# A change to a kernel

A Trainium2 kernel in Tile. Each change is traced through the code before it is run; then its result is given, and at the end why.

## The inputs

From the reference program:

~~~python
D_MODEL = 1024
BATCH = 1
SEQ = 512
DEPTH = 1
CTX_LEN = 256
GRID_W = 64
FOURIER_W = 512
FOURIER_GROUPS = 8
RWKV_W = D_MODEL - FOURIER_W
HEAD = 64
N_HEADS = RWKV_W // HEAD
N_DIR = 2
DECAY_RANK = 64
ICLR_RANK = 64
GATE_RANK = 128
D_FF = 2816
RWKV_PROJ_W = 3 * RWKV_W + N_DIR * DECAY_RANK + N_DIR * ICLR_RANK + GATE_RANK
PROJ_W = FOURIER_W + RWKV_PROJ_W
NORM_EPS = 1e-6
GN_EPS = 64e-5
KK_EPS = 1e-12
N_HEADS_2 = 8
HEAD_DIM = 64
D_ATT = N_HEADS_2 * HEAD_DIM
WIN_ROWS_MAX = 8
WIN_COLS = 16
D_CONV = 512
CONV_WIDTH = 31
N_GROUPS = 4
EXPERTS_PER_GROUP = 8
N_EXPERTS = N_GROUPS * EXPERTS_PER_GROUP
TOP_K_IN_GROUP = 2
D_EXPERT = 512
MOE_BLOCK = 128
NEG_INF = -1e30
Q0 = 0
K0 = Q0 + D_ATT
V0 = K0 + D_ATT
GLU0 = V0 + D_ATT
GA0 = GLU0 + 2 * D_CONV
GB0 = GA0 + D_MODEL
D_IN = GB0 + D_MODEL
_drawn_inputs = setup_inputs
def setup_inputs(seed=0):
    out = dict(first_inputs(seed))
    for name, value in second_inputs(seed + 1).items():
        if name != "x":
            out[name + "_2"] = value
    return out
def setup_inputs(seed=0):
    import zlib
    import numpy as np
    out = dict(_drawn_inputs(seed))
    spreads = {}
    factors = {'ctx': 3.136,
     'c_ctx': 5.579,
     'norm1_g': 2.714,
     'norm2_g': 3.098,
     'decay_w2': 8.0,
     'iclr_a2': 5.759,
     'k_k': 8.0,
     'k_a': 5.389,
     'gn_g': 8.0,
     'gn_b': 8.0,
     'fourier_g': 4.579,
     'ffn_conv_b': 6.745,
     'ctx_2': 3.907,
     'b_mod_2': 6.845,
     'norm_mix_2': 8.0,
     'rpb_2': 8.0,
     'conv_b_2': 8.0,
     'conv_ln_g_2': 8.0,
     'conv_ln_b_2': 8.0,
     'norm_ffn_2': 4.977,
     'b_router_group_2': 8.0,
     'b_router_expert_2': 8.0,
     'final_norm_2': 2.832}
    for name, (base, spread) in spreads.items():
        noise = np.random.default_rng([zlib.crc32(name.encode()), seed]).standard_normal(out[name].shape)
        drawn = base * np.exp(spread * noise) if base else spread * noise
        out[name] = jnp.asarray(drawn.astype(out[name].dtype))
    for name, factor in factors.items():
        out[name] = (out[name] * factor).astype(out[name].dtype)
    return out
~~~

## The kernel

This version passes the check below. Parts that the changes do not touch are left out, as marked.

~~~python
import math
from contextlib import ExitStack
import numpy as np
import concourse.bass as bass
import concourse.tile as tile
from concourse import mybir
from concourse._compat import with_exitstack
F32 = mybir.dt.float32
F32R = mybir.dt.float32r
BF16 = mybir.dt.bfloat16
I32 = mybir.dt.int32
AF = mybir.ActivationFunctionType
OP = mybir.AluOpType
AX = mybir.AxisListType
PSUM = bass.MemoryType.PSUM
ENG = mybir.EngineType
D = 1024
T = 512
TC = 256
# ... lines 20 to 45 left out
        st = (i < t) if d == 0 else (i > t)
# ... lines 47 to 51 left out
    same = lambda s: (i[:, None] // s) == (i[None, :] // s)
# ... lines 53 to 63 left out
def _dft():
    k = np.arange(64)
    ang = 2 * np.pi * ((k[:, None] * k[None, :]) % 64) / 64
    C, S = np.cos(ang), np.sin(ang)
    cs = np.zeros((128, 4, 128))
    for g in range(2):
        gs = slice(64 * g, 64 * g + 64)
# ... lines 71 to 81 left out
    for var, J in enumerate((0, 1, 3)):
# ... lines 83 to 88 left out
    row = lambda a: np.tile(np.asarray(a, np.float32)[None, :], (128, 1))
# ... lines 90 to 114 left out
    taps = lambda w: np.concatenate([_cols(r) for r in np.asarray(w).reshape(-1, np.asarray(w).shape[-1])], axis=1)
# ... lines 116 to 123 left out
_VEC_N = dict(c=8, c_ctx=8, c_2=8, c_ctx_2=8, ada_b=48, b_mod_2=48, norm1_g=8, norm2_g=8, final_g=8, norm_mix_2=8,
              norm_ffn_2=8, final_norm_2=8, decay_w0=8, iclr_a0=8, k_k=4, k_a=4, r_k=4, gn_g=4, gn_b=4, fourier_g=4,
              ffn_conv_b=44, conv_b_2=4, conv_ln_g_2=4, conv_ln_b_2=4, rwkv_conv_w=36, ffn_conv_w=396, conv_w_2=124)
# ... lines 127 to 136 left out
def tile_kernel(ctx, tc, I, out, dump=None, stop=99):
    nc = tc.nc
    pe, dve, act, pool, sp = nc.tensor, nc.vector, nc.scalar, nc.gpsimd, nc.sync
    dump = dump or (lambda n, a: None)
    cst = ctx.enter_context(tc.tile_pool(name="cst", bufs=1))
    ps = ctx.enter_context(tc.tile_pool(name="ps", bufs=1, space=PSUM))
    opened = {}
    def opn(name, side=None):
        p = tc.tile_pool(name=name, bufs=1, side=side, reuse_waits="tile")
        opened[name] = p
        return p.__enter__()
    def cls(*names):
        for n in names or list(opened)[::-1]:
            opened.pop(n).__exit__(None, None, None)
    def bank(tag, bufs, shape=(128, 512)):
        return ps.tile(list(shape), F32, tag=tag, bufs=bufs, name=tag)
    RIGHT = "right"
# ... lines 154 to 160 left out
    def V(n, i=None):
        o, w = _VEC_OFF[n]
        return VT[:, o:o + w] if i is None else VT[:, o + i:o + i + 1]
    ident = C("ident")
    ones32 = cst.tile([128, 32], F32, name="ones32")
    pool.memset(ones32, 1.0)
    sum32 = cst.tile([128, 32], F32, name="sum32")
    pool.memset(sum32, 1.0 / 32)
    bias_c = cst.tile([128, 4], F32, name="bias_c")
# ... lines 170 to 174 left out
    xT = ctx.enter_context(tc.tile_pool(name="xp", bufs=1, reuse_waits="tile")).tile([128, 8, T], F32, name="xT")
    xk = lambda k: xT[:, k, :]
    XIN = [2]
    def load_fm(pool_, src, ntok, dst):
        for tb in range(ntok // 128):
            xin = pool_.tile([128, D], F32, tag="xin", bufs=XIN[0], name="xin")
            sp.dma_start(xin, src[tb * 128:(tb + 1) * 128, :])
            for hf in range(2):
                p = bank("mm", 3)
                for k in range(4):
                    pe.transpose(p[:, k * 128:(k + 1) * 128], xin[:, (hf * 4 + k) * 128:(hf * 4 + k + 1) * 128], ident)
                dve.tensor_copy(dst[:, hf * 4:hf * 4 + 4, tb * 128:(tb + 1) * 128],
# ... lines 187 to 201 stand in the diff
        for j in range(nb):
            pe.matmul(pc[:, j:j + 1], s4[:, 128 * j:128 * j + 128], sum32[:, :1], start=True, stop=True)
        sr = pool_.tile([128, 2, 4], F32, tag="rs", bufs=2, name="rs")
        act.activation(sr[:, 0, :nb], pc[:, :nb], AF.Sqrt, scale=1.0 / dim, bias=bias_c[:, eps_col:eps_col + 1])
        dve.reciprocal(sr[:, 1, :nb], sr[:, 0, :nb])
        pb = bank(*tag)
        for j in range(nb):
            pe.matmul(pb[:, 128 * j:128 * j + 128], sr[:, 1, j:j + 1].to_broadcast([128, 128]), ident, start=True,
                      stop=True)
        return pb
    def head_sums(o, sq, nb):
        for b in range(nb):
            pe.matmul(o[:, b], sq[:, 128 * b:128 * b + 128], C("hind")[:, 0::16], start=True, stop=True)
    def head_bcast(o, rc, nb):
        for b in range(nb):
            for h in range(2):
                pe.matmul(o[64 * h:64 * h + 64, 128 * b:128 * b + 128], rc[:, b, h:h + 1].to_broadcast([128, 64]), ident,
                          start=True, stop=True, skip_group_check=True)
    def rsqrt_of(pool_, pk, nb, scale, eps_col):
        rc = pool_.tile([128, 2, nb, 2], F32, tag=f"rc{nb}", bufs=2, name="rc")
        act.activation(rc[:, 0], pk, AF.Sqrt, scale=scale, bias=bias_c[:, eps_col:eps_col + 1])
        dve.reciprocal(rc[:, 1], rc[:, 0])
        return rc[:, 1]
    def modulate(xk, scale, shift, hH, hL, eng):
        for k in range(8):
            act.activation(hH(k), xk(k), AF.Identity, scale=scale(k), bias=shift(k))
            dve.tensor_scalar(xk(k), xk(k), scale(k), shift(k), op0=OP.mult, op1=OP.add)
            eng(k).tensor_tensor(hL(k), xk(k), hH(k).bitcast(F32), op=OP.subtract)
    def normed(pool_, xk, yk, ntok, tag=("nrm", 1)):
# ... lines 231 to 244 stand in the diff
            self.have = {}
            self.parts, self.pbufs = pool_, 2
        def fetch(self, b):
            w = min(self.blk, self.src.shape[1] - b * self.blk)
            raw = self.pool.tile([128, self.kt, self.blk], F32, tag="wraw", bufs=self.bufs, name="wraw")
            self.last = self.eng.dma_start(raw[:, :, :w], self.src[:, b * self.blk:b * self.blk + w].rearrange(
                "(k p) n -> p k n", p=128))
            return raw
        def get(self, m):
            if m in self.have:
                return self.have[m]
            per = self.blk // 128
            if m // per not in self.have.setdefault("raw", {}):
                self.have["raw"] = {m // per: self.fetch(m // per)}
            raw = self.have["raw"][m // per][:, :, (m % per) * 128:(m % per) * 128 + 128]
            H = self.parts.tile([128, self.kt, 128], F32R, tag="wH", bufs=self.pbufs, name="wH")
            L = self.parts.tile([128, self.kt, 128], F32R, tag="wL", bufs=self.pbufs, name="wL")
            act.activation(H, raw, AF.Copy)
            pool.tensor_tensor(L, raw, H.bitcast(F32), op=OP.subtract)
            return H, L
    def dense(o, wHL, k0, k1, hH, hL, start=True, stop=True, off=0):
        H, L = wHL
        n = k1 - k0
        for i, k in enumerate(range(k0, k1)):
            st, en = start and i == 0, stop and i == n - 1
            pe.matmul(o, H[:, k, :], hH(k), start=st, stop=False)
            pe.matmul(o, H[:, k, :], hL(k), start=False, stop=False)
            pe.matmul(o, L[:, k, :], hH(k), start=False, stop=en)
# ... lines 273 to 278 left out
    def mods_parts(pool_, b, r, ncol, eng=sp):
        W, bias = ((I["ada_w"], "ada_b"), (I["w_mod_2"], "b_mod_2"))[b]
        nj, nq, o = ncol // 4, ncol // 512, ncol // 128 * r
        pm = bank("nrm", 1)
        for k in range(8):
            w = pool_.tile([128, ncol], F32, tag="wmod", bufs=4 if ncol > 1024 else 2, name="wmod")
            eng.dma_start(w, W[128 * k:128 * k + 128, ncol * r:ncol * r + ncol])
            for j in range(4):
                pe.matmul(pm[32 * j:32 * j + 32, :nj], silu_c[:, b, k, :], w[:, nj * j:nj * j + nj],
                          start=k == 0, stop=k == 7, skip_group_check=True)
            yield
        sm = pool_.tile([128, nj], F32, tag="smod", bufs=1, name="smod")
        act.activation(sm[:, :nj], pm[:, :nj], AF.Copy)
        yield
        pt = bank("nrm", 1)
        for q in range(nq):
            pe.transpose(pt[:, 128 * q:128 * q + 128], sm[:, 128 * q:128 * q + 128], ident)
        for v in range(2):
            dve.tensor_tensor(MOD[:, b, v, o:o + 4 * nq].rearrange("p (j q) -> p q j", q=nq),
                              pt[:, :128 * nq].rearrange("p (q j m) -> p q j m", q=nq, j=4)[:, :, :, v],
                              V(bias)[:, o:o + 4 * nq].rearrange("p (j q) -> p q j", q=nq), op=OP.add)
        yield
    def mods(*a):
        for _ in mods_parts(*a):
# ... lines 303 to 311 left out
    def mvec(b, v, which, k):
        i = ("sh1", "sc1", "g1", "sh2", "sc2", "g2").index(which) * 8 + k
        return MOD[:, b, v, i:i + 1]
    SCL = cst.tile([128, 2, 2, 2, 8], F32, name="SCL")
    def scales(b, v, which, g):
        i = 8 if which == 0 else 32
        dve.scalar_tensor_tensor(SCL[:, b, v, which], MOD[:, b, v, i:i + 8], 1.0, V(g), op0=OP.add, op1=OP.mult)
# ... lines 319 to 323 left out
    W2 = fx.tile([128, 512], F32, name="W2")
    A2 = fx.tile([128, 512], F32, name="A2")
    half = fx.tile([128, 2, 8], F32, name="half")
# ... lines 327 to 336 left out
    hH = inr.tile([128, 8, T], F32R, name="hH")
    hL = inr.tile([128, 8, T], F32R, name="hL")
    ph1 = opn("ph1")
    cH = ph1.tile([128, 8, TC], F32R, name="cH")
    cL = ph1.tile([128, 8, TC], F32R, name="cL")
    ip = opn("ph0")
    cT = ip.tile([128, 8, TC], F32, name="cT")
    xn = ip.tile([128, 8, T], F32, name="xn")
    kh, kl = (lambda k: hH[:, k, :]), (lambda k: hL[:, k, :])
    ck, cl = (lambda k: cH[:, k, :]), (lambda k: cL[:, k, :])
    XIN[0] = 6
    load_fm(ip, I["ctx"], TC, cT)
    load_fm(ip, I["x"], T, xT)
    XIN[0] = 2
# ... lines 351 to 353 left out
    ws = Stream(inr, I["w_in"], 8, 128)
    ws.pbufs = 1
    ws.have[8] = ws.get(8)
# ... lines 357 to 364 left out
    def split(dstH, dstL, src):
        act.activation(dstH, src, AF.Copy)
        dve.tensor_tensor(dstL, src, dstH.bitcast(F32), op=OP.subtract)
    def conv3(y, x, n, i):
        cw = lambda tap: V("rwkv_conv_w", tap * 12 + i)
        act.activation(y, x, AF.Copy, scale=cw(1))
# ... lines 371 to 374 left out
    NT = T + TC
    cls("ph0")
    ph2 = opn("ph2")
    ws.parts, ws.pbufs = ph2, 2
# ... lines 379 to 386 left out
        pc = bank("ch", 2)[:, :TC]
# ... lines 388 to 411 left out
    sums = [joint(m) for m in (8, 9)]
# ... lines 413 to 418 left out
    for i in range(4):
        for b0, nb in ((0, 2), (2, 4)):
            pb = bank("inv", 2)[:, :128 * nb]
# ... lines 422 to 436 left out
    ws.parts, ws.pbufs = inr, 1
    def late():
        jobs = iter(range(2, 6))
        for i, m in enumerate((0, 1, 2, 3, 4, 5, 6, 7, 18)):
# ... lines 441 to 450 left out
            raw = inr.tile([128, T], F32, tag="st", bufs=2, name="st")
# ... lines 452 to 455 left out
            st = inr.tile([128, T], F32, tag="st", bufs=2, name="st")
# ... lines 457 to 465 left out
    SEG = {}
# ... lines 467 to 480 left out
            sp.dma_start(bass.AP(tensor=t[:].tensor, offset=t[:].offset, ap=[[PITCH, 16], [512, 8], [1, 512]]), z)
            sp.dma_start(t[:, 4096:], z[:16, :64])
            l.append(t)
    def diag(t):
        a = t[:]
# ... lines 486 to 492 stand in the diff
        t0 = TC + 128 * ls if lat else 128 * (s if d == 0 else 1 - s)
        tk = slice(t0, t0 + 128)
        def seg(pool_, nm, src, o):
            t = pool_.tile([128, 4, 128], F32, tag=nm, bufs=PB, name=nm)
            sp.dma_start(t, src[:, :, o:o + 128])
            return t
        Ks, KKs = seg(rx, "Ks", k_sp, t0), seg(rx, "KKs", kk_sp, t0)
        Rs = seg(rq2, "Rs", r_sp, t0 - TC) if lat else None
        sg = rx.tile([128, 4, 2, 65], F32, tag="sg", bufs=PB, name="sg")
        av = rx.tile([128, 4, 128], F32, tag="av", bufs=PB, name="av")
        for src, w, col in ((TW, W2, 0), (AD, A2, 1)):
# ... lines 504 to 507 left out
            for p in range(4):
                x = pp[:, 128 * p:128 * p + 128]
                o = av[:, p, :] if col else sg[:, p, :, 1:]
                act.activation(o, x if col else x.rearrange("p (c t) -> p c t", c=2), AF.Tanh, scale=0.5,
                               bias=half[:, col, 4 * d + p:4 * d + p + 1])
# ... lines 513 to 522 left out
        act.activation(Ef, sg, AF.Exp, scale=-sgn)
        act.activation(Eb, sg, AF.Exp, scale=sgn, bias=bias_c[:, 3:4])
        yield
        PC = rq.tile([128, 4, 2, 1], F32, tag=f"PC{d}", bufs=3, name="PC")
# ... lines 527 to 530 left out
        ch = lambda a: a.rearrange("p a (c t) -> p a c t", c=2)
# ... lines 532 to 593 left out
    def base(d):
# ... lines 595 to 597 left out
        W = rx.tile([64, 16, 16], F32, tag="Wt", bufs=2, name="Wt")
# ... lines 599 to 662 left out
    def chain(d, j):
# ... lines 664 to 700 left out
        if s >= 2:
            lc = (t0 - TC) // 64 + c
            py = ps2[:, 1]
            for p in range(4):
                for hs in heads:
                    pe.matmul(py[hs, p, :], GV[hs, p, hs], AR[hs, p, c, 1, :], start=True, stop=False,
                              skip_group_check=True)
                for h, hs in enumerate(heads):
                    pe.matmul(py[hs, p, :], UV[:, p, hs], Ar[:, p, h, :], start=False, stop=True,
                              skip_group_check=True)
# ... lines 711 to 724 left out
    def fourier_tables():
        cs = fp.tile([128, 512], F32, name="cs")
# ... lines 727 to 764 left out
    def w_out(pool_, src0, HL, g):
        ws = Stream(pool_, I["w_out"][src0:src0 + 512, :], 4, 128, 1 if g is None else 2)
        ws.pbufs = ws.bufs
        H, L = HL
        pick = (lambda a: a) if g is None else (lambda a: part(a, g))
        for m in range(8):
            p = bank(*(("nrm", 1) if g is None else ("mm", 3)))
            p = p if g is None else p[:, :256]
            dense(p, ws.get(m), 0, 4, lambda k: pick(H[:, k, :]), lambda k: pick(L[:, k, :]))
            x = pick(xT[:, m, :])
            dve.scalar_tensor_tensor(x, like(p, x), mvec(0, 0, "g1", m), x, op0=OP.mult, op1=OP.add)
            yield
    def fourier_out():
# ... lines 778 to 784 stand in the diff
            split(FH[:, m, :], FL[:, m, :], fy[:, m, :])
        dump("YHf", fy)
        yield
        yield from w_out(fo, 0, (FH, FL), None)
    def fillers():
        for m in range(4):
            yield from fourier(m)
# ... lines 792 to 802 stand in the diff
            return a.rearrange("p (a t) -> p a t", a=4)[:, sl]
        return a.rearrange("p q (a t) -> p q a t", a=4)[:, :, sl]
    def readout(g):
        def load(src, nm):
            t = sub.tile([128, 4, 2, 128], F32, tag=nm, bufs=1, name=nm)
            sp.dma_start(t, part(src, g))
# ... lines 809 to 864 left out
    def output(g):
        yield from readout(g)
        yield from w_out(wo, 512, (RH, RL), g)
    for s in range(-1, 6):
# ... lines 869 to 873 left out
        if s == 1:
            for _ in pace[0]:
                pass
            cls("inr")
            rq2 = opn("chp2", "right")
            YE = rq2.tile([128, 4, 2, 128], F32, name="YE")
            fy = opn("fyp", "right").tile([128, 4, T], F32, name="fy")
            fp = opn("fou", "right")
            cs, tab = fourier_tables()
            pace[:] = [fillers(), 0.0, PACE]
        if s == 5:
            for _ in pace[0]:
                pass
            cls("fhl", "fyp", "chx")
# ... lines 888 to 894 stand in the diff
        even, odd = [], []
        if s >= 0:
            for d in range(2):
                even += [chain(d, 2 * s), levels(d, 2 * s + 1)]
                odd.append(chain(d, 2 * s + 1))
        if s < 5:
            for d in range(2):
                even.append(ahead(d, s + 1))
                odd.append(invert(d, s + 1))
        together(*even)
# ... lines 905 to 996 stand in the diff
    sp.dma_start(WR, I["w_router"])
    CB = mc.tile([128, 36], F32, name="CB")
    sp.dma_start(CB, I["b_router"])
    PS = mc.tile([128, 2, 8], F32, name="PS")
    RB16 = mc.tile([128, 2, 128], BF16, name="RB16")
    pool.dma_start(RB16.rearrange("p a n -> p (a n)"), I["rank"])
    def rc(n):
# ... lines 1004 to 1014 stand in the diff
            pt = bank("inv", 2)
            pe.transpose(pt[:8, :128], a, ident)
            st = mc.tile([8, 128], F32, tag="st8", bufs=1, name="st8")
            act.activation(st, pt[:8, :128], AF.Copy)
            sp.dma_start(md[v], st)
            sp.dma_start(PS[:, v], md[v].rearrange("j q -> (j q)").rearrange("(p k) -> p k", k=8))
        pc = bank("inv", 2)
        for k in range(8):
            pe.matmul(pc[:, :36], sh[:, k:k + 1].to_broadcast([128, 128]), WR[:, k, :], start=k == 0, stop=k == 7)
# ... lines 1024 to 1091 stand in the diff
        NM = tp.tile([128, 3, 32], F32, name="NM")
        sp.dma_start(NM, I["att_mask"])
        def conv(m):
            pa = bank("mm", 3)
            dense(pa, ws.get(12 + m), 0, 8, kh, kl)
            pg = bank("mm", 3)
            dense(pg, ws.get(16 + m), 0, 8, kh, kl)
            sg = tp.tile([128, T], F32, tag="sgl", bufs=1, name="sgl")
            act.activation(sg, pg, AF.Sigmoid)
            u = tp.tile([128, T + 30], F32, tag="u", bufs=2, name="u")
# ... lines 1102 to 1113 left out
        def attend(i, J, B8):
            var = (0, 1, 1, 2)[J]
            po = bank("ch", 2)[:, :128]
            w0 = (0, 8, 24, 32)[J]
            PT = []
            for h in range(2):
# ... lines 1120 to 1125 left out
                L = tp.tile([128, 256], F32, tag="Ls", bufs=2, name="Ls")
                dve.tensor_tensor(L, p[:, :256], B8[h][:, var].rearrange("p r c -> p (r c)"), op=OP.add)
                st = tp.tile([128, 8], F32, tag="st", bufs=4, name="st")
# ... lines 1129 to 1136 left out
                dve.tensor_scalar(P, P, st[:, 6:7], None, op0=OP.mult)
                pt = bank("inv", 2)
                for n in range(4):
                    pe.transpose(pt[:, 128 * n:128 * n + 128], P[:, 128 * n:128 * n + 128], ident)
                x = tp.tile([128, 4, 128], F32, tag="PT", bufs=2, name="PT")
                act.activation(x, pt.rearrange("p (n c) -> p n c", n=4), AF.Copy)
                PT.append(x)
            for n in range(4):
                for h in range(2):
                    hs = slice(64 * h, 64 * h + 64)
                    v = Vw[:, i, 2 * J + n, hs] if n < 2 else Vx[:, i, n - 2, hs]
# ... lines 1148 to 1153 stand in the diff
            for h in range(2):
                b = tp.tile([128, 3, 8, 32], F32, tag="B8", bufs=2, name="B8")
                for var, off in enumerate((16, 8, 0)):
                    pool.tensor_tensor(b[:, var], RB[:, 2 * i + h, :, off:off + 32],
                                       NM[:, var:var + 1, :].to_broadcast([128, 8, 32]), op=OP.add)
# ... lines 1159 to 1169 stand in the diff
        ATL = mp.tile([128, 4, T], F32R, name="ATL")
        CH = mp.tile([128, 4, T], F32R, name="CH")
        CL = mp.tile([128, 4, T], F32R, name="CL")
        for i in range(4):
            split(ATH[:, i, :], ATL[:, i, :], ATT[:, i, :])
        mean_w = mp.tile([128, 128], F32, name="mean_w")
        pool.memset(mean_w, 1.0 / 512)
        pm = bank("nrm", 1)
        for i in range(4):
            pe.matmul(pm, mean_w, CY[:, i, :], start=i == 0, stop=i == 3)
        for i in range(4):
            dve.tensor_tensor(CY[:, i, :], CY[:, i, :], pm, op=OP.subtract)
        pb = rstd_bcast(mp, lambda k: CY[:, k, :], 4, T, 512, 0)
# ... lines 1183 to 1187 left out
        with tc.tile_pool(name="mrw", bufs=1, reuse_waits="tile") as mw:
            wsb = Stream(mw, W2[:, 28 * 128:], 8, 128, bufs=2)
            wsa = Stream(mw, I["w_att_out_2"], 4, 128, bufs=2)
            wsc = Stream(mw, I["w_conv_out_2"], 4, 128, bufs=2)
            for m in range(8):
                p = bank("mm", 3)
                dense(p, wsb.get(m), 0, 8, kh, kl)
                gb = mw.tile([128, T], F32, tag="gb", bufs=2, name="gb")
                act.activation(gb, p, AF.Sigmoid)
                pa = bank("inv", 2)
                dense(pa, wsa.get(m), 0, 4, lambda k: ATH[:, k, :], lambda k: ATL[:, k, :])
                pc = bank("ch", 2)
                dense(pc, wsc.get(m), 0, 4, lambda k: CH[:, k, :], lambda k: CL[:, k, :])
# ... lines 1201 to 1209 stand in the diff
    GT = mo.tile([128, 2, 4], F32, name="GT")
    GTE = [mo.tile([128, 4, 32], F32R, name=f"GTE{i}") for i in range(2)]
    OV = mo.tile([128, 16], I32, name="OV")
    LG = mo.tile([128, 4, 36], F32, name="LG")
    mwp = opn("moew")
    WLOAD = {}
    def fetch(P):
        W = WLOAD[P] = {}
        def get(n, e, k, h):
            W[n, e % 2, h] = weight(I[n][e].rearrange("(p k) n -> p (k n)", k=k)[:, 2048 * h:2048 * h + 2048])
# ... lines 1220 to 1232 left out
    with tc.tile_pool(name="wow", bufs=1, side=RIGHT, reuse_waits="tile") as mw:
# ... lines 1234 to 1237 left out
        ws = Stream(mw, I["w_o_2"], 8, 128)
# ... lines 1239 to 1241 left out
        def after(m):
            x = xT[:, m, :]
            sq = mw.tile([128, T], F32, tag="sq", bufs=2, name="sq")
# ... lines 1245 to 1248 left out
            pt = bank("inv", 2)
# ... lines 1250 to 1252 left out
        for m in range(8):
# ... lines 1254 to 1257 left out
            with tc.issue_after(ws.last.ins):
                for _ in range(2 if m < 4 else 1):
                    next(fetching, None)
            dve.scalar_tensor_tensor(xT[:, m, :], p, mvec(1, 0, "g1", m), xT[:, m, :], op0=OP.mult, op1=OP.add)
# ... lines 1262 to 1264 left out
        s4 = mw.tile([128, T], F32, tag="sq", bufs=2, name="sq")
        act.activation(s4, psq, AF.Copy)
        pc = bank("inv", 2)
        for j in range(4):
            pe.matmul(pc[:, j:j + 1], s4[:, 128 * j:128 * j + 128], sum32[:, :1], start=True, stop=True)
        act.activation(RS[:, 0], pc[:, :4], AF.Sqrt, scale=1.0 / D, bias=bias_c[:, 0:1])
# ... lines 1271 to 1276 stand in the diff
        for j in range(4):
# ... lines 1278 to 1284 stand in the diff
        return
    ex = opn("ex", "right")
    rstd = RS[:, 1]
    SB = ex.tile([128, 2, T], F32, name="SB")
    SLO = ex.tile([128, 2, 4], F32, name="SLO")
    HT = [ex.tile([128, 4, 8, 128], F32R, name=f"HT{i}") for i in range(2)]
    rt = opn("rt", "right")
    def small(shape, nm, dt=F32):
        return rt.tile([128] + list(shape), dt, name=nm)
    def bl(a, n):
        return a[:, :, None].to_broadcast([128, a.shape[1], n])
# ... lines 1296 to 1304 left out
    ge, gs = small([4, 4], "ge"), small([4], "gs")
# ... lines 1306 to 1311 left out
        act.activation(t, x, AF.Identity, scale=rstd[:, tb:tb + 1])
# ... lines 1313 to 1321 left out
    exd, dn = small([4], "ex"), small([4], "dn")
# ... lines 1323 to 1367 left out
        dve.reduce_sum(gs, ge, axis=AX.X)
        dve.scalar_tensor_tensor(dn, exd, 1.0, gs, op0=OP.add, op1=OP.mult)
# ... lines 1370 to 1402 left out
        pg = bank("inv", 2)
# ... lines 1404 to 1421 left out
        py = [bank("ch", 2) for _ in range(2)]
# ... lines 1423 to 1428 left out
        H = e2p.tile([128, D], F32R, tag="YH", bufs=1, name="YH")
        L = e2p.tile([128, D], F32R, tag="YL", bufs=1, name="YL")
        for hf in range(2):
# ... lines 1432 to 1462 left out
    for P in range(NE // 2):
# ... lines 1464 to 1466 left out
        W = WLOAD.pop(P)
# ... lines 1468 to 1492 left out
    with tc.For_i(0, nblk, 1) as b:
        eb = nc.values_load(OV[0:1, bass.ds(b, 1)], engines=[ENG.SP], min_val=0, max_val=NE - 1)
        W = {}
# ... lines 1496 to 1499 left out
        pg = bank("nrm", 1)
# ... lines 1501 to 1511 left out
        for _ in dispatch(XT[0], S, 64):
# ... lines 1513 to 1525 left out
        sq = fn.tile([128, D], F32, tag="fsq", bufs=2, name="fsq")
        act.activation(sq, xr, AF.Square, accum_out=fs[:, 0:1])
# ... lines 1528 to 1568 left out
    I = {k: nc.dram_tensor("in_" + k, v.shape, mybir.dt.from_np(v.dtype), kind="ExternalInput").ap()
         for k, v in A.items()}
# ... lines 1571 to 1575 left out
~~~

## The check

Each version is built for the chip and then run in the instruction-level simulator with its race detector on. The run must end, and the outputs must be finite and agree with the reference within bounds. A version can fail by a data race, a semaphore race, a deadlock, NaN or inf, wrong values, a read of memory that it has not written, or a refusal by the build. The simulator fills memory that was never written with NaN and refuses most reads of bytes that still belong to an earlier tile. Tile gives a tile its slot at its first write; tiles of one tag take their slots in the order in which the code first writes them, while other ready work may be reordered; a deadlock over slots is found when the kernel is built.

## Change 1, to the kernel above

~~~diff
--- before.py
+++ after.py
@@ -187,15 +187,15 @@
                                 p.rearrange("p (k t) -> p k t", k=4))
     def like(a, b):
         return a if len(b.shape) == 2 else a.rearrange("p (a t) -> p a t", a=b.shape[1])
-    def rstd_bcast(pool_, xk, nk, ntok, dim, eps_col, tag=("nrm", 1), sqb=2):
+    def rstd_bcast(pool_, xk, nk, ntok, dim, eps_col, tag=("nrm", 1), sq_=("sq", 2)):
         p4 = bank(*tag)
         for k in range(nk):
-            sq = pool_.tile([128, T], F32, tag="sq", bufs=sqb, name="sq")
+            sq = pool_.tile([128, ntok if sq_[0] == "sq2" else T], F32, tag=sq_[0], bufs=sq_[1], name="sq")
             act.activation(like(sq[:, :ntok], xk(k)), xk(k), AF.Square)
             j = k % 4
             pe.matmul(p4[32 * j:32 * j + 32, :ntok], ones32, sq[:, :ntok], start=k < 4, stop=k >= nk - 4,
                       skip_group_check=True)
-        s4 = pool_.tile([128, T], F32, tag="sq", bufs=sqb, name="sq")
+        s4 = pool_.tile([128, ntok if sq_[0] == "sq2" else T], F32, tag=sq_[0], bufs=sq_[1], name="sq")
         act.activation(s4[:, :ntok], p4[:, :ntok], AF.Copy)
         nb = ntok // 128
         pc = bank(*tag)
@@ -231,14 +231,15 @@
         pb = rstd_bcast(pool_, xk, 8, ntok, D, 0, tag)
         for k in range(8):
             dve.tensor_tensor(yk(k), xk(k), like(pb[:, :ntok], xk(k)), op=OP.mult)
-    def modulated(pool_, xk, ntok, scale, shift, hH, hL, tag=("nrm", 1)):
-        pb = rstd_bcast(pool_, xk, 8, ntok, D, 0, tag)
+    def two_parts(h, x, scale, pb, shift, hH, hL):
+        dve.scalar_tensor_tensor(h, x, scale, pb, op0=OP.mult, op1=OP.mult)
+        act.activation(hH, h, AF.Identity, bias=shift)
+        dve.scalar_tensor_tensor(hL, h, shift, hH.bitcast(F32), op0=OP.add, op1=OP.subtract)
+    def modulated(pool_, xk, ntok, scale, shift, hH, hL, tag=("nrm", 1), hm="hm", sq=("sq", 2)):
+        pb = rstd_bcast(pool_, xk, 8, ntok, D, 0, tag, sq)
         for k in range(8):
-            h = like(pool_.tile([128, T], F32, tag="hm", bufs=3, name="hm")[:, :ntok], xk(k))
-            dve.tensor_tensor(h, xk(k), like(pb[:, :ntok], xk(k)), op=OP.mult)
-            act.activation(hH(k), h, AF.Identity, scale=scale(k), bias=shift(k))
-            dve.tensor_scalar(h, h, scale(k), shift(k), op0=OP.mult, op1=OP.add)
-            dve.tensor_tensor(hL(k), h, hH(k).bitcast(F32), op=OP.subtract)
+            h = like(pool_.tile([128, ntok if hm == "hm2" else T], F32, tag=hm, bufs=3, name="hm")[:, :ntok], xk(k))
+            two_parts(h, xk(k), scale(k), like(pb[:, :ntok], xk(k)), shift(k), hH(k), hL(k))
     class Stream:
         def __init__(self, pool_, src, kt, blk, bufs=2, eng=sp):
             self.pool, self.src, self.kt, self.blk, self.bufs, self.eng = pool_, src, kt, blk, bufs, eng
@@ -486,7 +487,7 @@
         return bass.AP(tensor=a.tensor, offset=a.offset, ap=[[PITCH // 4, 64], [64, 16], [1, 16]])
     def chunk(t, c, h):
         return t[8 * c:8 * c + 8, :4096].rearrange("(q h) (i t) -> h i q t", h=2, t=64)[h]
-    PB, LATE, PACE, PACE5, LD, UB, GB = 1, 0.4, 0.25, 1.0, 7, 3, 5
+    PB, LATE, PACE, PACE5, LD, UB, GB, NB1 = 1, 0.4, 0.25, 1.0, 7, 3, 4, 2
     def prep(d, s):
         lat = s >= 2
         ls = s - 2 if d == 0 else 5 - s
@@ -778,7 +779,7 @@
         fo = opn("fhl", "right")
         FH = fo.tile([128, 4, T], F32R, name="FH")
         FL = fo.tile([128, 4, T], F32R, name="FL")
-        pb = rstd_bcast(fo, lambda k: fy[:, k, :], 4, T, 512, 0, sqb=1)
+        pb = rstd_bcast(fo, lambda k: fy[:, k, :], 4, T, 512, 0, sq_=("sq", 1))
         yield
         for m in range(4):
             dve.scalar_tensor_tensor(fy[:, m, :], fy[:, m, :], V("fourier_g", m), pb, op0=OP.mult, op1=OP.mult)
@@ -792,11 +793,13 @@
         cls("fou")
         out = fourier_out()
         next(out), next(out)
-        for j in range(6):
+        for j in range(NB1):
             yield from mods_parts(fl, 1, j, 1024)
-            for _ in range(1 + (j % 3 == 1)):
+            for _ in range(2):
                 next(out, None)
                 yield
+        for _ in out:
+            yield
     def part(a, g):
         sl = slice(1, 3) if g == 0 else slice(0, 4, 3)
         if len(a.shape) == 2:
@@ -888,7 +891,7 @@
             rh = opn("rhl", "right")
             RH = rh.tile([128, 4, T], F32R, name="RH")
             RL = rh.tile([128, 4, T], F32R, name="RL")
-            sub, wo = opn("rdo", "right"), opn("wo", "right")
+            wo, sub = opn("wo", "right"), opn("rdo", "right")
             G2 = sub.tile([128, 512], F32, name="G2")
             sp.dma_start(G2, I["gate_g2"])
             pace[:] = [output(0), 0.0, PACE5]
@@ -905,92 +908,12 @@
         together(*odd)
     for _ in pace[0]:
         pass
-    for _ in output(1):
-        pass
-    dump("YHr", RH)
-    dump("x1", xT)
+    cls("chl", "chp", "chc")
     scales(0, 0, 1, "norm2_g")
     for v in range(2):
         scales(1, v, 0, "norm_mix_2")
-    scales(1, 0, 1, "norm_ffn_2")
-    if stop <= 4:
-        cls()
-        return
-    cls()
-    yp = opn("yp")
-    YH = yp.tile([128, 8, T], F32R, name="YH")
-    YL = yp.tile([128, 8, T], F32R, name="YL")
-    with tc.tile_pool(name="ffr", bufs=1, side=RIGHT, reuse_waits="tile") as fr, tc.tile_pool(name="ffn", bufs=1, reuse_waits="tile") as fp:
-        AH = fr.tile([128, 22, T], F32R, name="AH")
-        AL = fr.tile([128, 22, T], F32R, name="AL")
-        hH, hL = YH, YL
-        for g in range(2):
-            modulated(fp, lambda k: part(xT[:, k, :], g), 256, lambda k: SCL[:, 0, 0, 1, k:k + 1],
-                      lambda k: mvec(0, 0, "sh2", k), lambda k: part(hH[:, k, :], g), lambda k: part(hL[:, k, :], g))
-        grid = lambda a: a.rearrange("p (r w) -> p r w", w=64)
-        taps = [(dy, dx) for dy in (-1, 0, 1) for dx in (-1, 0, 1) if (dy, dx) != (0, 0)]
-        def up(m):
-            raw = fp.tile([128, 8, 128], F32, tag="wu", bufs=3, name="wu")
-            sp.dma_start(raw, I["ffn_w_up"][:, 128 * m:128 * m + 128].rearrange("(k p) n -> p k n", p=128))
-            H = fp.tile([128, 8, 128], F32R, tag="uH", bufs=2, name="uH")
-            L = fp.tile([128, 8, 128], F32R, tag="uL", bufs=2, name="uL")
-            act.activation(H, raw, AF.Copy)
-            pool.tensor_tensor(L, raw, H.bitcast(F32), op=OP.subtract)
-            p = bank("mm", 3)
-            for g in range(2):
-                dense(part(p, g), (H, L), 0, 8, lambda k: part(hH[:, k, :], g), lambda k: part(hL[:, k, :], g))
-            y = fp.tile([128, T], F32, tag="cv", bufs=3, name="cv")
-            act.activation(y, p, AF.Identity, scale=V("ffn_conv_w", 4 * 44 + m), bias=V("ffn_conv_b", m))
-            pg, yg = grid(p), grid(y)
-            for dy, dx in taps:
-                r0, r1, c0, c1 = max(0, -dy), 8 - max(0, dy), max(0, -dx), 64 - max(0, dx)
-                o = yg[:, r0:r1, c0:c1]
-                dve.scalar_tensor_tensor(o, pg[:, r0 + dy:r1 + dy, c0 + dx:c1 + dx],
-                                         V("ffn_conv_w", (3 * (dy + 1) + dx + 1) * 44 + m), o, op0=OP.mult, op1=OP.add)
-            return y
-        def down(acc, half, i):
-            raw = fp.tile([128, 512], F32, tag="wd", bufs=3, name="wd")
-            sp.dma_start(raw, I["ffn_w_down"][128 * i:128 * i + 128, 512 * half:512 * half + 512])
-            H = fp.tile([128, 512], F32R, tag="dH", bufs=2, name="dH")
-            L = fp.tile([128, 512], F32R, tag="dL", bufs=2, name="dL")
-            act.activation(H, raw, AF.Copy)
-            pool.tensor_tensor(L, raw, H.bitcast(F32), op=OP.subtract)
-            for j in range(4):
-                cs = slice(128 * j, 128 * j + 128)
-                st, en = i == 0, i == 21
-                pe.matmul(acc[j], H[:, cs], AH[:, i, :], start=st, stop=False)
-                pe.matmul(acc[j], H[:, cs], AL[:, i, :], start=False, stop=False)
-                pe.matmul(acc[j], L[:, cs], AH[:, i, :], start=False, stop=en)
-        def finish(acc, half):
-            for j in range(4):
-                m = 4 * half + j
-                dve.scalar_tensor_tensor(xT[:, m, :], acc[j], mvec(0, 0, "g2", m), xT[:, m, :], op0=OP.mult, op1=OP.add)
-        accs = lambda: [bank(t, n) for t, n in (("inv", 2), ("inv", 2), ("ch", 2), ("ch", 2))]
-        acc = accs()
-        for i in range(22):
-            g, v = up(i), up(22 + i)
-            act.activation(g, g, AF.Silu)
-            dve.tensor_tensor(g, g, v, op=OP.mult)
-            split(AH[:, i, :], AL[:, i, :], g)
-            if i:
-                down(acc, 0, i - 1)
-        down(acc, 0, 21)
-        finish(acc, 0)
-        acc = accs()
-        for i in range(22):
-            down(acc, 1, i)
-        finish(acc, 1)
-        dump("x2", xT)
-        pb = rstd_bcast(fp, xk, 8, T, D, 0)
-        for k in range(8):
-            dve.scalar_tensor_tensor(xT[:, k, :], xT[:, k, :], V("final_g", k), pb, op0=OP.mult, op1=OP.mult)
-    cls("yp")
-    dump("x3", xT)
-    if stop <= 5:
-        return
     NE, NOV, NW = 32, 15, 10
     mc = opn("moec")
-    GROW = mc.tile([128, D], F32, name="GROW")
     RC = mc.tile([128, _RC.shape[1]], F32, name="RC")
     sp.dma_start(RC, I["rconst"])
     WR = mc.tile([128, 8, 36], F32, name="WR")
@@ -1004,11 +927,6 @@
         o, w = _RC_OFF[n]
         return RC[:, o:o + w]
     def router_constants():
-        for hf in range(2):
-            pt = bank("inv", 2)
-            for k in range(4):
-                pe.transpose(pt[:, 128 * k:128 * k + 128], mvec(1, 0, "g2", 4 * hf + k).to_broadcast([128, 128]), ident)
-            act.activation(GROW[:, 512 * hf:512 * hf + 512], pt, AF.Copy)
         md = dram.tile([2, 8, 128], F32, name="md")
         sh = MOD[:, 1, 0, 24:32]
         for v, a in enumerate((SCL[:, 1, 0, 1, :], sh)):
@@ -1024,68 +942,213 @@
         dve.tensor_tensor(CB, CB, pc[:, :36], op=OP.add)
         for k in range(8):
             dve.tensor_scalar(WR[:, k, :], WR[:, k, :], SCL[:, 1, 0, 1, k:k + 1], None, op0=OP.mult)
-    hp_ = tc.tile_pool(name="h2p", bufs=1, reuse_waits="tile")
-    hpool = hp_.__enter__()
-    hH = hpool.tile([128, 8, T], F32R, name="h3H")
-    hL = hpool.tile([128, 8, T], F32R, name="h3L")
+    yp = opn("yp")
+    hH = yp.tile([128, 8, T], F32R, name="hH2")
+    hL = yp.tile([128, 8, T], F32R, name="hL2")
     kh, kl = (lambda k: hH[:, k, :]), (lambda k: hL[:, k, :])
+    def feed_input(g, tag):
+        modulated(fp, lambda k: part(xT[:, k, :], g), 256, lambda k: SCL[:, 0, 0, 1, k:k + 1],
+                  lambda k: mvec(0, 0, "sh2", k), lambda k: part(hH[:, k, :], g), lambda k: part(hL[:, k, :], g),
+                  tag, "cv", ("cv", 3))
+    def up_weights(m):
+        raw = fp.tile([128, 8, 128], F32, tag="wu", bufs=2, name="wu")
+        sp.dma_start(raw, I["ffn_w_up"][:, 128 * m:128 * m + 128].rearrange("(k p) n -> p k n", p=128))
+        H = fp.tile([128, 8, 128], F32R, tag="uH", bufs=4, name="uH")
+        L = fp.tile([128, 8, 128], F32R, tag="uL", bufs=4, name="uL")
+        act.activation(H, raw, AF.Copy)
+        pool.tensor_tensor(L, raw, H.bitcast(F32), op=OP.subtract)
+        return H, L
+    def up(p, w, g):
+        dense(part(p, g), w, 0, 8, lambda k: part(hH[:, k, :], g), lambda k: part(hL[:, k, :], g))
+    for _ in readout(1):
+        pass
+    cls("rdo")
+    fp = opn("ffn")
+    feed_input(0, ("ch", 2))
+    for _ in w_out(wo, 512, (RH, RL), 1):
+        pass
+    dump("YHr", RH)
+    dump("x1", xT)
+    if stop <= 4:
+        cls()
+        return
+    began = {}
+    for m, t in ((0, "inv"), (22, "inv"), (1, "ch"), (23, "ch")):
+        began[m] = bank(t, 2), up_weights(m)
+        up(*began[m], 0)
+    feed_input(1, ("nrm", 1))
+    cls("wo", "rhl", "chp2", "fil", "fix")
+    fr = opn("ffr", "right")
+    AH = fr.tile([128, 22, T], F32R, name="AH")
+    AL = fr.tile([128, 22, T], F32R, name="AL")
+    grid = lambda a: a.rearrange("p (r w) -> p r w", w=64)
+    taps = [(dy, dx) for dy in (-1, 0, 1) for dx in (-1, 0, 1) if (dy, dx) != (0, 0)]
+    def lifted(m):
+        if m in began:
+            p, w = began[m]
+            up(p, w, 1)
+        else:
+            p, w = bank("mm", 3), up_weights(m)
+            dense(p, w, 0, 8, kh, kl)
+        y = fp.tile([128, T], F32, tag="cv", bufs=3, name="cv")
+        act.activation(y, p, AF.Identity, scale=V("ffn_conv_w", 4 * 44 + m), bias=V("ffn_conv_b", m))
+        pg, yg = grid(p), grid(y)
+        for dy, dx in taps:
+            r0, r1, c0, c1 = max(0, -dy), 8 - max(0, dy), max(0, -dx), 64 - max(0, dx)
+            o = yg[:, r0:r1, c0:c1]
+            dve.scalar_tensor_tensor(o, pg[:, r0 + dy:r1 + dy, c0 + dx:c1 + dx],
+                                     V("ffn_conv_w", (3 * (dy + 1) + dx + 1) * 44 + m), o, op0=OP.mult, op1=OP.add)
+        return y
+    def down(pool_, acc, c0, i):
+        w = 128 * len(acc)
+        raw = pool_.tile([128, w], F32, tag="wd", bufs=2 * 512 // w, name="wd")
+        sp.dma_start(raw, I["ffn_w_down"][128 * i:128 * i + 128, c0:c0 + w])
+        H = pool_.tile([128, w], F32R, tag="dH", bufs=2 if w == 512 else 3, name="dH")
+        L = pool_.tile([128, w], F32R, tag="dL", bufs=2 if w == 512 else 3, name="dL")
+        act.activation(H, raw, AF.Copy)
+        pool.tensor_tensor(L, raw, H.bitcast(F32), op=OP.subtract)
+        for j, o in enumerate(acc):
+            cs = slice(128 * j, 128 * j + 128)
+            pe.matmul(o, H[:, cs], AH[:, i, :], start=i == 0, stop=False)
+            pe.matmul(o, H[:, cs], AL[:, i, :], start=False, stop=False)
+            pe.matmul(o, L[:, cs], AH[:, i, :], start=False, stop=i == 21)
+    def finish(m, p):
+        dve.scalar_tensor_tensor(xT[:, m, :], p, mvec(0, 0, "g2", m), xT[:, m, :], op0=OP.mult, op1=OP.add)
+    acc = None
+    for i in range(24):
+        if i < 22:
+            g, v = lifted(i), lifted(22 + i)
+            act.activation(g, g, AF.Silu)
+            dve.tensor_tensor(g, g, v, op=OP.mult)
+            split(AH[:, i, :], AL[:, i, :], g)
+        if i >= 2:
+            acc = acc or [bank(t, 2) for t in ("inv", "inv", "ch", "ch")]
+            down(fp, acc, 0, i - 2)
+    for m in range(4):
+        finish(m, acc[m])
+    cls("ffn")
     W2 = I["w_in_2"]
-    atp = tc.tile_pool(name="attp", bufs=1, reuse_waits="tile")
-    ap = atp.__enter__()
+    inw = opn("inw")
+    ws = Stream(inw, W2, 8, 128)
+    cx = opn("cx")
+    cH = cx.tile([128, 8, TC], F32R, name="c2H")
+    cL = cx.tile([128, 8, TC], F32R, name="c2L")
+    ck, cl = (lambda k: cH[:, k, :]), (lambda k: cL[:, k, :])
+    gs = cx.tile([128, 8], F32, name="gs")
+    dve.tensor_tensor(gs, V("final_g"), SCL[:, 1, 0, 0, :], op=OP.mult)
+    ip = opn("ctmp")
+    cT = ip.tile([128, 8, TC], F32, name="c2T")
+    XIN[0] = 1
+    load_fm(ip, I["ctx_2"], TC, cT)
+    modulated(ip, lambda k: cT[:, k, :], TC, lambda k: SCL[:, 1, 1, 0, k:k + 1], lambda k: mvec(1, 1, "sh1", k), ck, cl,
+              hm="hm2", sq=("sq2", 2))
+    cls("ctmp")
+    ns, dn = opn("nsum"), opn("dn")
+    halves = ns.tile([128, 2], F32, name="halves")
+    pool.memset(halves, 0.0)
+    for v in range(2):
+        pool.memset(halves[64 * v:64 * v + 64, v:v + 1], 1.0 / 32)
+    pq = bank("nrm", 1)
+    PQ = [ns.tile([128, T], F32, name=f"PQ{v}") for v in range(2)]
+    def strip(j, a, start, stop):
+        pe.matmul(pq[32 * j:32 * j + 32], ones32, a, start=start, stop=stop, skip_group_check=True)
+    def squares(m):
+        for v in range(2):
+            sq = PQ[v] if m == 0 else ns.tile([128, T], F32, tag="sq", bufs=2, name="sq")
+            act.activation(sq, xk(m), AF.Square, scale=V("final_g", m) if v else 1.0)
+            if 0 < m < 6:
+                dve.tensor_tensor(PQ[v], PQ[v], sq, op=OP.add)
+            elif m >= 6:
+                strip(2 * v + m - 6, sq, m == 7, True)
+    for m in range(4):
+        squares(m)
+    for m0, t in ((4, "inv"), (6, "ch")):
+        acc = [bank(t, 2) for _ in range(2)]
+        for i in range(22):
+            down(dn, acc, 128 * m0, i)
+        if m0 == 6:
+            for v in range(2):
+                strip(2 * v, PQ[v], True, False)
+        for j in range(2):
+            finish(m0 + j, acc[j])
+            squares(m0 + j)
+    dump("x2", xT)
+    s4 = ns.tile([128, T], F32, tag="sq", bufs=2, name="sq")
+    act.activation(s4, pq, AF.Copy)
+    pc = bank("nrm", 1)
+    for j in range(4):
+        pe.matmul(pc[:, 2 * j:2 * j + 2], s4[:, 128 * j:128 * j + 128], halves, start=True, stop=True)
+    rr = cx.tile([128, 6, 4], F32, name="rr")
+    eps = bias_c[:, 0:1]
+    act.activation(rr[:, 0], pc[:, 0:8:2], AF.Sqrt, scale=1.0 / D, bias=eps)
+    dve.reciprocal(rr[:, 1], rr[:, 0])
+    dve.tensor_tensor(rr[:, 2], rr[:, 1], rr[:, 1], op=OP.mult)
+    dve.tensor_tensor(rr[:, 2], rr[:, 2], pc[:, 1:8:2], op=OP.mult)
+    act.activation(rr[:, 3], rr[:, 2], AF.Sqrt, scale=1.0 / D, bias=eps)
+    dve.reciprocal(rr[:, 4], rr[:, 3])
+    dve.tensor_tensor(rr[:, 5], rr[:, 1], rr[:, 4], op=OP.mult)
+    cls("dn", "nsum", "ffr")
+    def on_all(r):
+        pb = bank("nrm", 1)
+        for j in range(4):
+            pe.matmul(pb[:, 128 * j:128 * j + 128], r[:, j:j + 1].to_broadcast([128, 128]), ident, start=True, stop=True)
+        return pb
+    ip = opn("in2")
+    pb = on_all(rr[:, 5])
+    for k in range(8):
+        h = ip.tile([128, T], F32, tag="hm", bufs=3, name="hm")
+        two_parts(h, xk(k), gs[:, k:k + 1], pb, mvec(1, 0, "sh1", k), kh(k), kl(k))
+    pb = on_all(rr[:, 1])
+    for k in range(8):
+        dve.scalar_tensor_tensor(xT[:, k, :], xT[:, k, :], V("final_g", k), pb, op0=OP.mult, op1=OP.mult)
+    dump("x3", xT)
+    if stop <= 5:
+        cls()
+        return
+    GA = opn("g2r", "right").tile([128, 8, T], F32, name="GA")
+    g3 = opn("g3r", "right")
+    ATT = g3.tile([128, 4, T], F32, name="ATT")
+    CY = g3.tile([128, 4, T], F32, name="CY")
+    ap = opn("attp", "right")
     qP = ap.tile([128, 4, 4, 8, 16], F32, name="qP")
     kT = ap.tile([128, 4, T], F32, name="kT")
     kC = ap.tile([128, 4, TC], F32, name="kC")
     Vw = ap.tile([128, 4, 8, 128], F32, name="Vw")
     Vx = ap.tile([128, 4, 2, 128], F32, name="Vx")
-    with tc.tile_pool(name="in2", bufs=1, reuse_waits="tile") as ip:
-        cH = ip.tile([128, 8, TC], F32R, name="c2H")
-        cL = ip.tile([128, 8, TC], F32R, name="c2L")
-        cT = ip.tile([128, 8, TC], F32, name="c2T")
-        load_fm(ip, I["ctx_2"], TC, cT)
-        modulated(ip, lambda k: cT[:, k, :], TC, lambda k: SCL[:, 1, 1, 0, k:k + 1], lambda k: mvec(1, 1, "sh1", k),
-                  lambda k: cH[:, k, :], lambda k: cL[:, k, :])
-        modulated(ip, xk, T, lambda k: SCL[:, 1, 0, 0, k:k + 1], lambda k: mvec(1, 0, "sh1", k), kh, kl)
-        ws = Stream(ip, W2, 8, 256)
-        ck, cl = (lambda k: cH[:, k, :]), (lambda k: cL[:, k, :])
-        for m in range(12):
-            w = ws.get(m)
-            i = m % 4
-            p = bank("mm", 3)
-            dense(p, w, 0, 8, kh, kl)
-            if m >= 4:
-                pc = bank("ch", 2)[:, :TC]
-                dense(pc, w, 0, 8, ck, cl)
-            if m < 4:
-                for J in range(4):
-                    act.activation(qP[:, i, J], p.rearrange("p (r c) -> p r c", r=8)[:, :, 16 * J:16 * J + 16], AF.Copy)
-            elif m < 8:
-                act.activation(kT[:, i, :], p, AF.Copy)
-                dve.tensor_copy(kC[:, i, :], pc)
-            else:
-                vc = ip.tile([128, 4, 8, 32], F32, tag="vc", bufs=2, name="vc")
-                for J, w0 in enumerate((0, 8, 24, 32)):
-                    act.activation(vc[:, J], p.rearrange("p (r c) -> p r c", r=8)[:, :, w0:w0 + 32], AF.Copy)
-                vx = ip.tile([128, TC], F32, tag="vx", bufs=2, name="vx")
-                dve.tensor_copy(vx, pc)
-                vcf = vc.rearrange("p j r c -> p (j r c)")
-                for g in range(2):
-                    pt = bank("inv", 2)
-                    for n in range(4):
-                        pe.transpose(pt[:, 128 * n:128 * n + 128], vcf[:, 128 * (4 * g + n):128 * (4 * g + n) + 128], ident)
-                    dve.tensor_copy(Vw[:, i, 4 * g:4 * g + 4, :], pt.rearrange("p (n c) -> p n c", n=4))
+    for m in range(4, 12):
+        i = m % 4
+        pc = bank("inv", 2)[:, :TC]
+        dense(pc, ws.get(m), 0, 8, ck, cl)
+        if m < 8:
+            act.activation(kC[:, i, :], pc, AF.Copy)
+            continue
+        vx = ip.tile([128, TC], F32, tag="vx", bufs=2, name="vx")
+        act.activation(vx, pc, AF.Copy)
+        pt = bank("ch", 2)
+        for n in range(2):
+            pe.transpose(pt[:, 128 * n:128 * n + 128], vx[:, 128 * n:128 * n + 128], ident)
+        act.activation(Vx[:, i], pt[:, :256].rearrange("p (n c) -> p n c", n=2), AF.Copy)
+    for m in range(12):
+        i = m % 4
+        p = bank("mm", 3)
+        dense(p, ws.get(m), 0, 8, kh, kl)
+        if m < 4:
+            for J in range(4):
+                act.activation(qP[:, i, J], p.rearrange("p (r c) -> p r c", r=8)[:, :, 16 * J:16 * J + 16], AF.Copy)
+        elif m < 8:
+            act.activation(kT[:, i, :], p, AF.Copy)
+        else:
+            vc = ip.tile([128, 4, 8, 32], F32, tag="vc", bufs=2, name="vc")
+            for J, w0 in enumerate((0, 8, 24, 32)):
+                act.activation(vc[:, J], p.rearrange("p (r c) -> p r c", r=8)[:, :, w0:w0 + 32], AF.Copy)
+            vcf = vc.rearrange("p j r c -> p (j r c)")
+            for g in range(2):
                 pt = bank("inv", 2)
-                for n in range(2):
-                    pe.transpose(pt[:, 128 * n:128 * n + 128], vx[:, 128 * n:128 * n + 128], ident)
-                dve.tensor_copy(Vx[:, i], pt[:, :256].rearrange("p (n c) -> p n c", n=2))
-    g2p = tc.tile_pool(name="g2r", bufs=1, side=RIGHT, reuse_waits="tile")
-    gr = g2p.__enter__()
-    GA = gr.tile([128, 8, T], F32, name="GA")
-    g3p = tc.tile_pool(name="g3r", bufs=1, side=RIGHT, reuse_waits="tile")
-    gr = g3p.__enter__()
-    ATT = gr.tile([128, 4, T], F32, name="ATT")
-    CY = gr.tile([128, 4, T], F32, name="CY")
+                for n in range(4):
+                    pe.transpose(pt[:, 128 * n:128 * n + 128], vcf[:, 128 * (4 * g + n):128 * (4 * g + n) + 128], ident)
+                dve.tensor_copy(Vw[:, i, 4 * g:4 * g + 4, :], pt.rearrange("p (n c) -> p n c", n=4))
+    cls("in2", "cx")
     with tc.tile_pool(name="att2", bufs=1, reuse_waits="tile") as tp:
-        ws = Stream(tp, W2, 8, 256)
         RB = tp.tile([128, 8, 8, 48], F32, name="RB")
         sp.dma_start(RB, I["rpb_rows"])
         dve.tensor_scalar(RB, RB, 8.0, None, op0=OP.mult)
@@ -1148,6 +1211,7 @@
                     pe.matmul(po[hs, :], v, PT[h][:, n, :], start=n == 0, stop=n == 3, skip_group_check=True)
             dve.tensor_copy(ATT[:, i, :].rearrange("p (r c) -> p r c", r=8)[:, :, 16 * J:16 * J + 16],
                             po.rearrange("p (r c) -> p r c", r=8))
+        modulation = (x for j in range(2 * NB1, 12) for x in mods_parts(tp, 1, j, 512))
         for i in range(4):
             conv(i)
             B8 = []
@@ -1159,11 +1223,16 @@
                 B8.append(b)
             for J in range(4):
                 attend(i, J, B8)
+                for _ in range(4):
+                    next(modulation, None)
                 if J % 2:
                     gate_a(2 * i + J // 2)
-            if i == 2:
+            if i == 3:
+                for _ in modulation:
+                    pass
+                scales(1, 0, 1, "norm_ffn_2")
                 router_constants()
-    atp.__exit__(None, None, None)
+    cls("attp", "inw")
     dump("att", ATT)
     with tc.tile_pool(name="mrg", bufs=1, reuse_waits="tile") as mp:
         ATH = mp.tile([128, 4, T], F32R, name="ATH")
@@ -1201,9 +1270,9 @@
                 dve.tensor_tensor(GA[:, m, :], GA[:, m, :], pa, op=OP.mult)
                 dve.tensor_tensor(gb, gb, pc, op=OP.mult)
                 dve.tensor_tensor(GA[:, m, :], gb, GA[:, m, :], op=OP.add)
-    hp_.__exit__(None, None, None)
-    g3p.__exit__(None, None, None)
+    cls("yp", "g3r")
     mo = opn("moe")
+    GROW = mo.tile([128, D], F32, name="GROW")
     XM = mo.tile([128, 4, D], F32, name="XM")
     RS = mo.tile([128, 2, 4], F32, name="RS")
     SLF = mo.tile([128, 2, 4], F32, name="SLF")
@@ -1271,6 +1340,11 @@
         dve.reciprocal(RS[:, 1], RS[:, 0])
         for _ in fetching:
             pass
+        for hf in range(2):
+            pt = bank("mm", 3)
+            for k in range(4):
+                pe.transpose(pt[:, 128 * k:128 * k + 128], mvec(1, 0, "g2", 4 * hf + k).to_broadcast([128, 128]), ident)
+            act.activation(GROW[:, 512 * hf:512 * hf + 512], pt, AF.Copy)
         LT = mw.tile([128, T], F32, tag="sq", bufs=2, name="sq")[:36]
         dve.tensor_copy(LT, plg[:36])
         pl = bank("inv", 2)[:, :144].rearrange("p (b n) -> p b n", b=4)
@@ -1278,7 +1352,7 @@
             pe.transpose(pl[:, j, :], LT[:, 128 * j:128 * j + 128], ident[:36, :36])
         dve.tensor_tensor(LG, pl, RS[:, 1, :, None].to_broadcast([128, 4, 36]), op=OP.mult)
         dve.tensor_tensor(LG, LG, CB[:, None, :].to_broadcast([128, 4, 36]), op=OP.add)
-    g2p.__exit__(None, None, None)
+    cls("g2r")
     dump("xmid", xT)
     if stop <= 6:
         cls()
~~~

### Trace

1. Hunks in order.
- `rstd_bcast`: the `sq` tag becomes a parameter beside bufs, and the width follows from the tag.
- `modulated`: the new `two_parts` computes x·scale·rstd, then adds shift.
- `GB` goes 5→4; `NB1`=2 is new.
- `fourier_out`: `sq_=("sq",1)`.
- `fillers`: 2 `mods_parts` of 1024 columns instead of 6; `out` is drained.
- Pools `wo` and `rdo` swap open order.
- FFN is moved and rewritten, `moec` opens earlier, and `GROW` moves to `moe`.
- New: `began`, `lifted`, fused double norm (`pq`, `PQ`, `strip`, `halves`, `rr`, `on_all`), reordered projections.
- Remaining block-2 modulation is deferred into attention as 512-column pieces.
- Pool closes go through `cls`.

2. `two_parts`. h = (x·scale)·pb; hH = round(h+shift); hL = (h+shift) − hH. The sum is h+shift, as before. Only `pb` is a PSUM input, which is legal for VectorE.

3. Are the `MOD` block-2 columns written before they are read? With ncol=1024, o = 8r, so j=0,1 write columns 0..15 (sh1, sc1).
- `scales(1,v,0)` reads 8:16 and `mvec(1,·,"sh1")` reads 0..7. `fillers` is drained at s==5, so both are covered.
- Deferred pieces: o = 4r, r=4..11, columns 16..47.
- Each piece yields 10 times, 80 in total. The loop takes 64 and `for _ in modulation` takes the rest.
- `scales(1,0,1)` (32:40) and `router_constants` (24:32) follow the drain. g1 and g2 are read later still. No early read.

4. `mods_parts` with ncol=512: nj=128, nq=1. `pm` ("nrm",1) stays open across yields during attention. The printed `conv`, `attend` and `router_constants` use mm, ch and inv. The body of `gate_a` is left out. `pt` follows the copy of `pm` into `sm`, so the slot frees in order.

5. Pool order.
- Right side at s==5: `chp2`, `rhl`, `wo`, `rdo`. `rdo` closes first, then wo, rhl, chp2. This explains the swap.
- The opening lines of chl, chp, chc, fil and fix are left out.
- Left side: moec, yp, ffn (closed), inw, cx, ctmp (closed), nsum, dn (both closed), in2. `cls("in2","cx")` then `inw`, then `yp` is stack order.
- Right side later: ffr closes; g2r, g3r, attp open; attp, g3r, g2r close. Consistent.

6. `feed_input(0,("ch",2))`. Group 0 of `xT` is finished by `output(0)`, drained before. `p4`, `pc` and `pb` alternate over two ch slots, and `p4` is released once `s4` is copied. The `sq` and `h` tiles share tag "cv" at [128,T], bufs 3, matching `y`. `w_out` for group 1 writes only `part(·,1)` on mm banks.

7. Do the `began` banks survive their two halves?
- Banks inv, inv, ch, ch hold m=0, 22, 1, 23. The four uH/uL slots hold the four weights.
- `up(...,0)` writes columns 128..383 with start=True.
- `up(...,1)` writes columns 0..127 and 384..511, again with start=True. The Trainium skill, "PSUM — Partial Sum Buffer", states that this clears the bits over the bank and leaves the data. Group 0 is already finished, so its values stand.
- `feed_input(1)` uses nrm, which no `began` tile holds.
- i=0 and i=1 consume all four tiles and free the uH slots for m=2 onward.
- `acc` is taken at i=2, after those reads are traced. No slot cycle forms.

8. `down`. For i=2..23 it runs tiles 0..21, each after `AH[:, i-2]` is split; start is at 0 and stop at 21. With w=512 the raw bufs are 2·512/512 = 2. In `dn`, w=256 gives bufs 4, with c0=512 then 768, so m=4,5 and m=6,7 are written. All eight `finish` calls occur.

9. Fused sums in `pq`.
- `PQ[v]` is written at m=0 and accumulates m=1..5.
- At m0=6, `strip(2v, PQ[v], True, False)` comes after `squares(5)` and starts quadrants 0 and 2.
- m=6 gives strip 2v with start False, which accumulates onto PQ in that quadrant.
- m=7 gives strip 2v+1 with start True, in quadrants 1 and 3.
- Does that start wipe the other groups? The zero region covers only the quadrants written, and each strip has its own quadrant. All 128 partitions of `pq` get written.
- `halves` column v is 1/32 on partitions 64v..64v+63, so column 0 sums quadrants 0 and 1 (Σx²) and column 1 sums quadrants 2 and 3 (Σ(gx)²).
- `pc[:, 2j+v]` matches the strides `0:8:2` and `1:8:2`.

10. The norm algebra. r1 = 1/√(Σx²/D+eps) and y = x·g·r1. Σy² = r1²·Σ(gx)² = `rr[:,2]`, and r2 = `rr[:,4]`. The modulated input is x·(g·SCL)·(r1·r2)+shift, which is `gs` times `rr[:,5]`. It reads the unscaled `xT`; the in-place scaling is traced afterwards with the second nrm bank. Both eps use `bias_c[:,0]`, the column the removed calls used.

11. `hH`/`hL` in `yp` are overwritten by `two_parts` after the last `lifted` reads, which is a tracked write-after-read on one tile. The nrm users run as ctx `modulated`, `pq`, `pc`, `pb`, `pb`, each read before the next is written.

12. Stream `ws` with blk 128: `get` does not store H and L in `have`, and the raw cache keeps one block. m=4..11, then 0..11, then 12.. each refetch correctly. The first fetch is traced after the norm, and `down` takes no wH slot. `inw` stays open through `att2`. The ctx projection fills `kC` (m 4..7) and `Vx` (m 8..11) for i=0..3.

13. SBUF per partition, new pools only. `cst` sizes are left out, so no total can be formed.
- FFN: xT 16, moec about 3 plus RC, yp 32, ffr 88, ffn = cv 6 + wu 8 + uH/uL 32 + wd/dH/dL 12 = 58. Sum about 197 KiB. The old layout had 16+32+88+fp (sq 4, hm 6, wu 12, 16, cv 6, wd 6, 8 = 58) = 194. Growth is `moec` alone.
- ctx phase: 16+3+32+88, inw 24, cx 16, ctmp 8+4+2+3 = 17, sum 196.
- Tail: nsum 8 and dn 10 replace ctmp, 197.
- Attention: 16+3+32+24, g2r 16, g3r 16, attp 8+8+4+16+4 = 40, cx 16, in2 16, sum 179. `att2` swaps cx and in2 for RB 12 plus work tiles.
- Before `cls("wo",…)`: ffn 58, moec, yp 32, xT 16, rhl 16, wo, chp2, fil and fix, without ffr.
- About 197 plus `cst` against roughly 208 KiB is tight, but not shown to overflow.

14. `GROW` is written in the `wow` block from g2 columns 40..47, which exist since step 3. Its mm banks follow the w_o loop. Its readers are left out, and they lie after this block. The names `gs`, `dn` and `ns` are rebound later by `small`, with no stale use printed. The uses of `GB` are left out.

15. Weighing. No printed line gives a race, an unwritten read or a slot cycle. The riskiest new access is the quadrant-wise accumulation in `pq`, closed by `strip(2 * v, PQ[v], True, False)` before m=6 and `start = m == 7` on the odd quadrants. The residual risk is SBUF space in the FFN phases and the value of `GB`. The forecast is a pass.

Verdict before the run: it passes the check (chance of passing: 66 in 100).

### Result

The version passed the check.

## Why change 1 passed

A near version failed with a data race:

~~~text
PsumBankConflict: PSUM bank conflict (core 0): PE WRITE(nrm_10485) and the earlier PE WRITE(nrm_10485) both use PSUM bank 7, partitions 0-31, and nothing orders them: the earlier instruction is PE instruction #5516 and engine PE is only synchronized with PE instructions through #5504. PSUM collision: two Tensor Engine matmuls from different row tiles (stationary operands at SBUF partitions 0 and 64, tiling mode 64x128) write the same PSUM bank quadrant (partitions 0-127 and 0-127) without ordering. The PE array runs different row tiles of one tiling mode concurrently; on trn2 this is NRT error 1004 (PSUM_COLLISION) at 4 or more fp32 columns per matmul and silently wrong sums at 1-2 columns.
[cut]
~~~

From that version to this one:

~~~diff
--- before.py
+++ after.py
@@ -1045,4 +1045,8 @@
     cls("ctmp")
     ns, dn = opn("nsum"), opn("dn")
+    halves = ns.tile([128, 2], F32, name="halves")
+    pool.memset(halves, 0.0)
+    for v in range(2):
+        pool.memset(halves[64 * v:64 * v + 64, v:v + 1], 1.0 / 32)
     pq = bank("nrm", 1)
     PQ = [ns.tile([128, T], F32, name=f"PQ{v}") for v in range(2)]
@@ -1073,14 +1077,12 @@
     act.activation(s4, pq, AF.Copy)
     pc = bank("nrm", 1)
-    for v in range(2):
-        for j in range(4):
-            pe.matmul(pc[:, 4 * v + j:4 * v + j + 1], s4[64 * v:64 * v + 64, 128 * j:128 * j + 128],
-                      sum32[64 * v:64 * v + 64, :1], start=True, stop=True)
+    for j in range(4):
+        pe.matmul(pc[:, 2 * j:2 * j + 2], s4[:, 128 * j:128 * j + 128], halves, start=True, stop=True)
     rr = cx.tile([128, 6, 4], F32, name="rr")
     eps = bias_c[:, 0:1]
-    act.activation(rr[:, 0], pc[:, :4], AF.Sqrt, scale=1.0 / D, bias=eps)
+    act.activation(rr[:, 0], pc[:, 0:8:2], AF.Sqrt, scale=1.0 / D, bias=eps)
     dve.reciprocal(rr[:, 1], rr[:, 0])
     dve.tensor_tensor(rr[:, 2], rr[:, 1], rr[:, 1], op=OP.mult)
-    dve.tensor_tensor(rr[:, 2], rr[:, 2], pc[:, 4:8], op=OP.mult)
+    dve.tensor_tensor(rr[:, 2], rr[:, 2], pc[:, 1:8:2], op=OP.mult)
     act.activation(rr[:, 3], rr[:, 2], AF.Sqrt, scale=1.0 / D, bias=eps)
     dve.reciprocal(rr[:, 4], rr[:, 3])
~~~

The tightest place is the step that turns the four quadrant strips of `pq` into two sums per token. The line `pe.matmul(pc[:, 2 * j:2 * j + 2], s4[:, 128 * j:128 * j + 128], halves, start=True, stop=True)` contracts over all 128 partitions. The mask `halves` (1/32 on partitions 64v..64v+63 of column v, 0 elsewhere) separates Σx² from Σ(g·x)². All four matmuls therefore use the full array, and none sits in another row tile. Column 2j+v matches the reads `pc[:, 0:8:2]` and `pc[:, 1:8:2]`.

The near version split the sums by slicing `s4[64 * v:64 * v + 64, ...]`. That placed stationary operands at partitions 0 and 64, both writing partitions 0-127 of the one `nrm` bank `pc`. The message names those partitions, tiling mode 64x128 and bank 7; the pair is likely a v=0 and a v=1 matmul of that loop.

The rule stands in the message and in the Trainium skill, "PSUM — Partial Sum Buffer": different row tiles of one tiling mode may not write one bank quadrant unsynchronised. Both agree that at 1-2 columns, as there, the chip gives silently wrong sums rather than error 1004. The older `sum32[:, :1]` matmuls in `rstd_bcast` are safe because they read all 128 partitions. Neither version was run on a chip.

The trace in hindsight. The forecast was right. Step 9 decided it, but it checked `halves` for values and strides without asking about row tiles, which is what that line protects; step 15 named the `strip` starts as riskiest instead. The sums of step 13 hold on a recount: `dn` is wd 4 + dH 3 + dL 3 = 10 and `nsum` is 8, so the tail is 196-17+18 = 197, and the attention sum is 16+3+32+24+16+16+40+16+16 = 179. Step 14 says that `small` rebinds `ns`, but the printed lines show this only for `gs` and `dn`. Steps 4 (`gate_a`), 5 (pool openings), 13 (`cst`, `RC`) and 14 (`GB`, `GROW` readers) rested on left-out lines. The pass settles SBUF space and `GB` = 4 for this check.

To carry over. When a change adds matmuls that write one PSUM tile, check the start partition and height of each stationary operand: slices at different partitions are different row tiles and, in one tiling mode, must not share a bank quadrant unordered. A masked operand over all 128 partitions keeps them in one tile.
